# A change to a kernel

A Trainium2 kernel in raw Bass for eight cores. Each change is traced through the code before it is run; then its result is given, and at the end why.

## The inputs

From the reference program:

~~~python
D_MODEL = 1024
BATCH = 8
SEQ = 2048
DEPTH = 1
EPS = 1e-6
MLA_HEADS = 8
MLA_NOPE = 64
MLA_ROPE = 32
MLA_VDIM = 64
MLA_Q_RANK = 384
MLA_KV_RANK = 256
MLA_QK = MLA_NOPE + MLA_ROPE
MLA_WIDTH = MLA_HEADS * MLA_VDIM
ROPE_THETA = 10000.0
Q_BLOCK = 128
GLA_HEADS = 4
GLA_DK = D_MODEL // 2
GLA_DV = D_MODEL
GLA_HK = GLA_DK // GLA_HEADS
GLA_HV = GLA_DV // GLA_HEADS
GLA_GATE_RANK = 16
GLA_GATE_NORM = 16.0
GLA_CHUNK = 64
SPLITS = (MLA_Q_RANK, MLA_KV_RANK, MLA_ROPE, MLA_WIDTH,
          GLA_DK, GLA_DK, GLA_DV, GLA_GATE_RANK, GLA_DV,
          D_MODEL, D_MODEL)
D_IN = sum(SPLITS)
def setup_inputs(seed: int = 0) -> dict:
    key = jax.random.key(seed)
    ks = jax.random.split(key, 20)
    def w(k, shape, fan_in):
        return jax.random.normal(k, shape, jnp.float32) * fan_in ** -0.5
    def gain(k, shape):
        return 1.0 + 0.02 * jax.random.normal(k, shape, jnp.float32)
    x = jax.random.normal(ks[0], (BATCH, SEQ, D_MODEL), jnp.float32)
    positions = (jnp.arange(SEQ, dtype=jnp.int32)[None, :]
                 + jax.random.randint(ks[1], (BATCH, 1), 0, 64, dtype=jnp.int32))
    return {
        'x': x,
        'positions': positions,
        'g_in': gain(ks[2], (DEPTH, D_MODEL)),
        'w_in': w(ks[3], (DEPTH, D_MODEL, D_IN), D_MODEL),
        'g_q': gain(ks[4], (DEPTH, MLA_Q_RANK)),
        'w_uq': w(ks[5], (DEPTH, MLA_Q_RANK, MLA_HEADS * MLA_QK), MLA_Q_RANK),
        'g_kv': gain(ks[6], (DEPTH, MLA_KV_RANK)),
        'w_ukv': w(ks[7], (DEPTH, MLA_KV_RANK, MLA_HEADS * (MLA_NOPE + MLA_VDIM)), MLA_KV_RANK),
        'w_gla_gate': w(ks[8], (DEPTH, GLA_GATE_RANK, GLA_DK), GLA_GATE_RANK),
        'b_gla_gate': 0.01 * jax.random.normal(ks[9], (DEPTH, GLA_DK), jnp.float32),
        'g_gla': gain(ks[10], (DEPTH, GLA_HV)),
        'w_proj_mla': w(ks[11], (DEPTH, MLA_WIDTH, D_MODEL), MLA_WIDTH),
        'w_proj_gla': w(ks[12], (DEPTH, GLA_DV, D_MODEL), GLA_DV),
        'w_out': w(ks[13], (DEPTH, D_MODEL, D_MODEL), D_MODEL),
        'g_final': gain(ks[14], (D_MODEL,)),
    }
~~~

## The kernel

This version passes the check below. Parts that the changes do not touch are left out, as marked.

~~~python
import math
import numpy as np
import concourse.bass as bass
import concourse.mybir as mybir
from concourse.bass_utils import run_bass_kernel_spmd
F32 = mybir.dt.float32
BF16 = mybir.dt.bfloat16
I32 = mybir.dt.int32
AF = mybir.ActivationFunctionType
ALU = mybir.AluOpType
DSZ = {F32: 4, BF16: 2, I32: 4}
S = 2048
D = 1024
NT = 16
NC4 = 4
EPS = 1e-6
DIN = 6320
# ... lines 18 to 23 stand in the diff
TWO_PI = 2 * math.pi
C1 = 6.28125
C2 = TWO_PI - C1
class Arena:
# ... lines 28 to 31 left out
        self.views = {F32: self.t}
    def at(self, off, dtype, n):
        sz = DSZ[dtype]
        assert off % 4 == 0 and off + n * sz <= self.nbytes, ("SBUF arena overflow", off, n * sz, self.nbytes)
# ... lines 36 to 42 stand in the diff
class Banks:
    def __init__(self, nc):
        self.full = [nc.alloc_semaphore(f"bank{b}_full") for b in range(8)]
        self.drained = [nc.alloc_semaphore(f"bank{b}_drained") for b in range(8)]
        self.n_full = [0] * 8
        self.n_drained = [0] * 8
        self.of = {}
    def take(self, key, b, drains=1, fills=1):
        before = self.n_drained[b]
        self.n_full[b] += fills
        self.n_drained[b] += drains
        self.of[key] = (b, self.n_full[b], before, self.n_drained[b])
class Engine:
# ... lines 56 to 58 left out
    def wait_ge(self, sem, value):
        if value > self.seen.get(sem.name, 0):
            self.seen[sem.name] = value
            self.e.wait_ge(sem, value)
BLOCKS = ("qg", "kg", "vg0", "vg1", "zg0", "zg1", "zm", "wpm", "gm0", "gm1", "pg0", "gg0", "pg1", "gg1", "wo0", "wo1")
def r3(ap, a):
    return ap.rearrange("p (a b) -> p a b", a=a)
def k3(dram2d):
    return dram2d.rearrange("(kc p) n -> p kc n", p=128)
PIECES = {"lat": 8, "sm": 8, "X1": 3, "X2": 3, "q": 3, "k": 2, "v": 4, "qg": 8, "kg": 8}
def group(key):
# ... lines 70 to 100 stand in the diff
    out = []
    fill, done, cost, total = [], 0, 0.0, 1.0
    def weight(u):
        p, c, hh, k = units[u]
        return 0.6 + 0.6 if k == 2 * c + 1 else 1.0
    ends = [v for v, (p, c, hh, k) in enumerate(units) if k == 2 * c + 1]
    for u in range(len(units) + 5):
        if u < len(units):
            if u % UNITS == 0:
# ... lines 110 to 116 stand in the diff
                        groups += [("q", p + 1, c), mine.pop(0), ("k", p + 1, c), ("v", p + 1, c)]
                groups += mine
                out += fill[done:]
                fill, done, cost = [f for g in groups for f in group(g)], 0, 0.0
# ... lines 121 to 146 left out
def order_gla():
    zg = [("zg", m, c) for c in range(NC4) for m in range(8)]
    zm = [("zm", m, c) for m in range(4) for c in range(NC4)]
    groups = zg + zm
# ... lines 151 to 166 left out
    return out + groups[done:]
def order_merge():
    return [(which, m, c) for which in ("ym", "yg") for m in range(8) for c in range(NC4)]
def build_program():
    nc = bass.Bass("TRN2", target_bir_lowering=False)
# ... lines 172 to 179 stand in the diff
    wblk_d = din("w_blocks", [len(BLOCKS) * 128, 4096])
    gq_d = din("g_q", [128, 3])
    wuq_d = din("w_uq", [128, 3 * 768])
    gkv_d = din("g_kv", [128, 2])
    wukv_d = din("w_ukv", [128, 2 * 1024])
# ... lines 185 to 189 left out
    A = Arena(nc, 212736)
    psum = nc.alloc_psum_tensor("psum", [128, 4096], F32)
    psum_b = psum.bitcast(BF16)
    B = Banks(nc)
    def bank(i):
        return psum[:, i * 512:(i + 1) * 512]
    def bank2(i):
        return r3(psum[:, i * 512:(i + 2) * 512], 2)
    def bank_b(i):
        return psum_b[:, i * 1024:(i + 1) * 1024]
    hT = r3(A.tile(BF16, 8 * S), 8)
    slots = [A.tile(BF16, 4096) for _ in range(4)]
    off_oT = (A.top + 63) // 64 * 64
    oT = r3(A.tile(BF16, 4 * S), 4)
    junk = A.tile(BF16, D)
    ident_b = A.tile(BF16, 128)
    ident_f = A.tile(F32, 128)
    ones_b = A.tile(BF16, 128)
    maskb = A.tile(BF16, 128)
    mask01 = A.tile(BF16, 128)
    eps_t = A.tile(F32, 1)
    half_t = A.tile(F32, 1)
# ... lines 212 to 217 stand in the diff
    nbg_t = A.tile(F32, 4)
    dec = r3(A.tile(F32, 4 * NT), 4)
    posi = A.tile(I32, NT)
    posf = A.tile(F32, NT)
    freqrow = A.tile(F32, 16)
    st0 = A.tile(F32, 3 * NT)
# ... lines 224 to 226 left out
    o_Q, o_V, o_PT, o_rc, o_K = 0, 16384, 28672, 34816, 38912
    o_cq, o_ckv, o_QR, o_wuq, o_wukv, o_qg, o_kg, o_end = 55296, 67584, 75776, 83968, 88576, 92672, 109056, 125440
    assert base + o_end <= A.nbytes, (base + o_end, A.nbytes)
    def at(off, dtype, n):
        return A.at(base + off, dtype, n)
    Qall = r3(at(o_Q, BF16, 4 * S), 4)
    alr = at(o_Q, F32, S)[96:128, :]
    wga = at(o_Q + 8192, F32, 512)[96:128, :]
    V = [r3(at(o_V + 6144 * i, BF16, NT * 192), NT) for i in range(2)]
    PT = [r3(at(o_PT + 2048 * i, BF16, 1024), 2) for i in range(NPT)]
    rc = [at(o_rc + 2048 * i, F32, 512) for i in range(2)]
    Kall = r3(at(o_K, BF16, 4 * S), 4)
    cqT = r3(at(o_cq, BF16, 3 * S), 3)
    ckvT = r3(at(o_ckv, BF16, 2 * S), 2)
    QR = [at(o_QR + 4096 * i, BF16, S) for i in range(2)]
    wuq = r3(at(o_wuq, BF16, 3 * 768), 3)
    wukv = r3(at(o_wukv, BF16, 2 * 1024), 2)
    qgT = r3(at(o_qg, BF16, 4 * S), 4)
# ... lines 245 to 260 stand in the diff
    gC = [at(o_K + 8192 + 2048 * i, F32, 512) for i in range(2)]
    rmask = at(o_K + 12288, F32, 512)
    kstt = [r3(at(o_K + 14336 + 512 * i, BF16, 256), 2) for i in range(2)]
    junk2 = [at(o_K + 15360 + 512 * i, BF16, 256) for i in range(2)]
    zu = [at(o_K + 1024 * i, BF16, 512) for i in range(3)]
# ... lines 266 to 282 left out
    FRONT, ATTN, GATES, GLA, MERGE = order_front(), order_attention(), order_gates(), order_gla(), order_merge()
# ... lines 284 to 288 left out
    def block_of(u):
        p, c, hh, k = UN[u]
        return (p * NC4 + c) * 2 + hh
    def block_ends(u):
# ... lines 293 to 312 stand in the diff
        elif st[0] == "PV" and block_ends(st[1]):
            n = block_of(st[1])
            B.take(("O", n), 6 + n % 2, fills=0)
    evac = {}
    for st in GATES:
# ... lines 318 to 323 left out
    for st in GLA:
        if st[0] in ("zg", "zm"):
# ... lines 326 to 337 left out
    for n, st in enumerate(MERGE):
# ... lines 339 to 341 left out
        for hf in range(2):
            B.take(("f", t, hf), 4 + hf + 2 * (t % 2))
    sem = nc.alloc_semaphore
    d_cq = [sem(f"d_cq{j}") for j in range(3)]
    d_ckv, d_sm = sem("d_ckv"), sem("d_sm")
    d_slot = [sem(f"d_slot{i}") for i in range(5)]
    d_wuq, d_wukv = sem("d_wuq"), sem("d_wukv")
    n_loads = [0] * 5
    W = {}
    def load(name, slot, after, kcn=8):
# ... lines 352 to 365 left out
    load("gg0", 0, ("zm", 3, 3))
    load("pg1", 1, ("y", "ym", 7, 3))
    load("gg1", 2, ("g", "ym", 3, 3))
    wcq = [r3(slots[0][:, 1024 * j:1024 * (j + 1)], 8) for j in range(3)]
# ... lines 370 to 378 stand in the diff
    v_kr1, v_kr, v_qr = sem("v_kr1"), sem("v_kr"), sem("v_qr")
    d_k0 = [sem(f"d_k0_{c}") for c in range(NC4)]
    d_q0 = [sem(f"d_q0_{c}") for c in range(NC4)]
    d_k1 = sem("d_k1")
    d_q = [None] + [sem(f"d_q{p}") for p in range(1, 4)]
    p_pv, a_rln, a_rc = sem("p_pv"), sem("a_rln"), sem("a_rc")
    d_wga, d_gla = sem("d_wga"), sem("d_gla")
    a_gexp, a_gln, v_scan, a_dec, a_gB, a_gC = (
        sem("a_gexp"), sem("a_gln"), sem("v_scan"), sem("a_dec"), sem("a_gB"), sem("a_gC"))
    v_qmul, v_kmul = sem("v_qmul"), sem("v_kmul")
    v_kst, a_sbf, a_oss, g_oms, g_ors = sem("v_kst"), sem("a_sbf"), sem("a_oss"), sem("g_oms"), sem("g_ors")
    v_zm, g_wg, v_yu, v_mT = sem("v_zm"), sem("g_wg"), sem("v_yu"), sem("v_mT")
    d_gfin = sem("d_gfin")
    d_wout = [sem("d_wout0"), sem("d_wout1")]
    d_xf = [sem(f"d_xf{i}") for i in range(NXB)]
    a_fss, a_fln, a_frs, v_oo = sem("a_fss"), sem("a_fln"), sem("a_frs"), sem("v_oo")
    d_out = [sem("d_out0"), sem("d_out1")]
    def full(key):
        b, n, _, _ = B.of[key]
        return B.full[b], n
# ... lines 399 to 439 stand in the diff
        engine.dma_start(out=ggl_t, in_=ggla_d).then_inc(d_gla, 16)
        for p in range(1, 4):
            if p >= 2:
                e.wait_ge(p_pv, UNITS * (p - 1))
            for h in range(2 * p, 2 * p + 2):
                for hf in range(2):
                    engine.dma_start(out=Qall[64 + 16 * hf:80 + 16 * hf, h % 4, :], in_=QR[hf][16 * h:16 * h + 16, :]).then_inc(d_q[p], 16)
        e.wait_ge(*drained(LAST_OT))
        engine.dma_start(out=gfin_bc, in_=gfin_d.to_broadcast([128, D])).then_inc(d_gfin, 16)
        for t in range(NXB):
            engine.dma_start(out=xf[t], in_=x_d[t * 128:(t + 1) * 128, :]).then_inc(d_xf[t], 16)
        for t in range(NT):
            e.wait_ge(v_oo, t + 1)
            if t == NT - 1:
                engine.dma_start(out=out_d[t * 128:(t + 1) * 128, 0:512], in_=oout[t % 2][:, 0:512]).then_inc(d_out[t % 2], 16)
                e.wait_ge(v_oo, t + 2)
                engine.dma_start(out=out_d[t * 128:(t + 1) * 128, 512:D], in_=oout[t % 2][:, 512:D]).then_inc(d_out[t % 2], 16)
# ... lines 457 to 459 left out
            if u < NT:
                engine.dma_start(out=xf[u % NXB], in_=x_d[u * 128:(u + 1) * 128, :]).then_inc(d_xf[u % NXB], 16)
        for k in range(2):
            e.wait_ge(d_out[k], 16 * (NT // 2 + k))
    def pool_program(engine):
        e = Engine(engine)
        TT = engine.tensor_tensor
        def load_slot(name):
            slot, _, _, dst, src, after = W[name]
            if after is not None:
                e.wait_ge(*full(after))
            engine.dma_start(out=dst, in_=src).then_inc(d_slot[slot], 16)
        engine.iota(iota_i, [[1, 128]], base=0, channel_multiplier=-1).then_inc(g_const, 1)
        for j in range(16):
            fj = float(np.float32(10000.0) ** np.float32(-j / 16.0))
            engine.memset(freqrow[:, j:j + 1], fj).then_inc(g_const, 1)
        for j in range(3):
# ... lines 477 to 505 stand in the diff
            e.wait_ge(*drained(("lat", 3, j)))
# ... lines 507 to 514 stand in the diff
        e.wait_ge(d_gla, 32)
        engine.tensor_scalar(out=nbg_t, in0=nbg_t, scalar1=-1.0, scalar2=None, op0=ALU.mult).then_inc(g_gcon, 1)
        load_slot("zg0")
        load_slot("zg1")
# ... lines 519 to 521 left out
        engine.memset(r3(rmask, 4)[:, :, 0:1], 0.0).then_inc(g_gcon, 1)
        load_slot("zm")
        load_slot("wpm")
        for u in range(2 * NT):
            ss = ss4[u % 2]
# ... lines 527 to 529 left out
            engine.tensor_scalar(out=ss[:, 2:4], in0=ss[:, 0:2], scalar1=1.0 / 256, scalar2=EPS, op0=ALU.mult, op1=ALU.add).then_inc(g_oms, 1)
            e.wait_ge(g_oms, u + 1)
            TT(out=ss[:, 4:6], in0=ss[:, 2:4], in1=mhalf[:, 0:2], op=ALU.pow).then_inc(g_ors, 1)
        load_slot("gm1")
        e.wait_ge(*drained(LAST_OT))
        load_slot("pg0")
        load_slot("gg0")
        def gains(name):
            slot, n, w = W[name][0:3]
            e.wait_ge(d_slot[slot], 16 * n)
            for par in range(2):
                half = w.rearrange("p (k two) n -> p k two n", two=2)[:, :, par, :]
                engine.tensor_scalar(out=half, in0=half, scalar1=ggl_t[:, par:par + 1], scalar2=None, op0=ALU.mult).then_inc(g_wg, 1)
        gains("pg0")
        e.wait_ge(v_zm, 16)
        for hf in range(2):
            i = BLOCKS.index(("wo0", "wo1")[hf])
            engine.dma_start(out=woutb[:, hf, :], in_=wblk_d[i * 128:(i + 1) * 128, :]).then_inc(d_wout[hf], 16)
# ... lines 548 to 550 left out
    def pe_program(engine):
        e = Engine(engine)
        def bank_free(key):
            b, _, before, _ = B.of[key]
            e.wait_ge(B.drained[b], before)
            return b
        def evacuated(key):
            e.wait_ge(*drained(key))
        def weights(name):
            slot, n, w = W[name][0:3]
            e.wait_ge(d_slot[slot], 16 * n)
# ... lines 562 to 570 stand in the diff
                c = key[1]
                sl = slice(c * 512, (c + 1) * 512)
                if kind == "sm":
                    e.wait_ge(d_sm, 16)
                    w = wsm[:, k, :]
                elif key[2] < 3:
                    e.wait_ge(d_cq[key[2]], 16)
                    w = wcq[key[2]][:, k, :]
# ... lines 579 to 585 stand in the diff
                c = key[1]
                c0 = 512 if kind == "X1" else 640
                e.wait_ge(v_w, 3)
# ... lines 589 to 592 left out
            elif kind == "q":
                _, p, c = key
# ... lines 595 to 599 left out
            elif kind == "k":
                _, p, c = key
# ... lines 602 to 606 left out
            elif kind == "v":
                _, p, c = key
# ... lines 609 to 616 left out
            else:
                _, l, c = key
# ... lines 619 to 624 left out
        for st in FRONT:
            if st[0] == "rtr":
                _, g, idx = st
                e.wait_ge(v_const, 2)
                e.wait_ge(a_sin, 2 * (g // 2) + idx + 1)
                b = bank_free(st)
                for k in range(4):
# ... lines 632 to 651 stand in the diff
                mm = engine.matmul(bank(b), lhsT=ones_b, rhs=sq[n_ones % 4], start=(j in (0, 3)), stop=(j in (2, 4)))
                n_ones += 1
                mm.then_inc(B.full[b] if j in (2, 4) else p_ones, 1)
        for st in ATTN:
            if st[0] == "S":
                u = st[1]
                p, c, hh, k2 = UN[u]
# ... lines 659 to 666 stand in the diff
                else:
                    e.wait_ge(d_q[p], 64)
                for m in range(2):
# ... lines 670 to 699 left out
        for st in GATES:
            if st[0] == "vg":
                _, t, hp = st
# ... lines 703 to 713 left out
        for st in GLA:
# ... lines 715 to 767 left out
        for st in MERGE:
            which, m, c = st
            sl = slice(c * 512, (c + 1) * 512)
# ... lines 771 to 789 left out
        for t in range(NT):
            e.wait_ge(v_mT, 28 + t // 4 + 1)
            for hf in range(2):
                e.wait_ge(d_wout[hf], 16)
# ... lines 794 to 797 left out
    def act_program(engine):
        e = Engine(engine)
        def filled(key):
            e.wait_ge(*full(key))
            return B.of[key][0]
# ... lines 803 to 816 stand in the diff
                for idx in range(2):
# ... lines 818 to 830 stand in the diff
                        e.wait_ge(*full(("norm", cc, jj)))
                    else:
# ... lines 833 to 856 stand in the diff
                dst = V[0][:, 4 * c:4 * c + 4, :].rearrange("p t (s e) -> p t s e", s=3)[:, :, 0:3:2, :]
                engine.activation(out=dst, in_=bank(b).rearrange("p (t s e) -> p t s e", t=4, s=2), func=AF.Copy).then_inc(B.drained[b], 1)
        for st in ATTN:
            if st[0] == "S":
# ... lines 861 to 868 left out
                engine.activation(out=PT[u % NPT][:, :, n0:512], in_=bank2(b)[:, :, n0:512], func=AF.Exp, scale=SCALE).then_inc(B.drained[b], 1)
# ... lines 870 to 887 left out
        for st in GATES:
            if st[0] == "vg" and evac[st] == "act":
                _, t, hp = st
                b = filled(st)
                engine.activation(out=vg[:, t, hp * 512:(hp + 1) * 512], in_=bank(b), func=AF.Copy).then_inc(B.drained[b], 1)
            elif st[0] == "gexp":
                _, c, l = st
# ... lines 895 to 916 left out
        for st in GLA:
# ... lines 918 to 950 left out
        for n, st in enumerate(MERGE):
# ... lines 952 to 973 left out
    def dve_program(engine):
        e = Engine(engine)
        def filled(key):
            e.wait_ge(*full(key))
            return B.of[key][0]
        def evacuated(key):
            e.wait_ge(*drained(key))
        TT, TS, STT, CP = engine.tensor_tensor, engine.tensor_scalar, engine.scalar_tensor_tensor, engine.tensor_copy
# ... lines 982 to 984 left out
        CP(out=ident_b, in_=ident_f).then_inc(v_const, 1)
# ... lines 986 to 989 left out
        CP(out=posf, in_=posi).then_inc(v_ang, 1)
        e.wait_ge(v_ang, 1)
        TT(out=r3(ang[0][:, 0:256], NT), in0=posf.unsqueeze(2).to_broadcast([128, NT, 16]), in1=freqrow.unsqueeze(1).to_broadcast([128, NT, 16]), op=ALU.mult).then_inc(v_ang, 1)
# ... lines 993 to 997 left out
        CP(out=ang[3], in_=ang_i[2]).then_inc(v_ang, 1)
        e.wait_ge(v_ang, 5)
        STT(out=ang[1], in0=ang[3], scalar=-C1, in1=ang[0], op0=ALU.mult, op1=ALU.add).then_inc(v_ang, 1)
        e.wait_ge(v_ang, 6)
        STT(out=ang[0], in0=ang[3], scalar=-C2, in1=ang[1], op0=ALU.mult, op1=ALU.add).then_inc(v_ang, 1)
# ... lines 1003 to 1006 left out
        TT(out=ang[1], in0=ang[0], in1=ang[2], op=ALU.add).then_inc(v_ang, 1)
        e.wait_ge(v_ang, 9)
        TT(out=ang[0], in0=ang[1], in1=ang[3], op=ALU.add).then_inc(v_ang, 1)
        e.wait_ge(v_ang, 10)
        TS(out=ang[1], in0=ang[0], scalar1=math.pi, scalar2=-math.pi, op0=ALU.min, op1=ALU.max).then_inc(v_ang, 1)
        def piece_done(key):
            kind = key[0]
            if kind == "X2":
                c = key[1]
                sl = slice(c * 512, (c + 1) * 512)
                for idx in range(2):
                    evacuated(("rtr", c, idx))
                if c > 0:
                    e.wait_ge(v_qr, 2 * c)
                b = filled(("X1", c))
                TT(out=ropet[0], in0=bank(b), in1=cosT[:, sl], op=ALU.mult)
                TT(out=ropet[3], in0=bank(b), in1=sinT[:, sl], op=ALU.mult).then_inc(B.drained[b], 1)
                b = filled(("X2", c))
                TT(out=ropet[1], in0=bank(b), in1=sinT[:, sl], op=ALU.mult)
                TT(out=ropet[2], in0=bank(b), in1=cosT[:, sl], op=ALU.mult).then_inc(B.drained[b], 1)
                evacuated(("X1", c))
                evacuated(("X2", c))
                TT(out=QR[0][:, sl], in0=ropet[0], in1=ropet[1], op=ALU.subtract).then_inc(v_qr, 1)
                TT(out=QR[1][:, sl], in0=ropet[2], in1=ropet[3], op=ALU.add).then_inc(v_qr, 1)
            elif kind in ("q", "k"):
                _, p, c = key
                sl = slice(c * 512, (c + 1) * 512)
                if p >= 2:
                    e.wait_ge(p_pv, UNITS * (p - 1))
                dst = Qall if kind == "q" else Kall
                i = 2 * (p % 2)
                b = filled(key)
                CP(out=dst[0:64, i, sl], in_=bank(b)[0:64, :])
                CP(out=dst[0:64, i + 1, sl], in_=bank(b)[64:128, :]).then_inc(B.drained[b], 1)
            elif kind == "v":
                _, p, c = key
                e.wait_ge(g_vones, 1 + p % 2)
                if p >= 2:
                    e.wait_ge(p_pv, UNITS * (p - 1))
                b = filled(key)
                dst = V[p % 2][:, 4 * c:4 * c + 4, :].rearrange("p t (s e) -> p t s e", s=3)[:, :, 0:3:2, :]
                CP(out=dst, in_=bank(b).rearrange("p (t s e) -> p t s e", t=4, s=2)).then_inc(B.drained[b], 1)
            elif kind in ("qg", "kg"):
                _, l, c = key
                b = filled(key)
                dst = qgT if kind == "qg" else kgT
                CP(out=dst[:, l, c * 512:(c + 1) * 512], in_=bank(b)).then_inc(B.drained[b], 1)
        for st in FRONT:
            if st[0] == "rtr":
# ... lines 1056 to 1104 stand in the diff
                p, c, hh, k2 = UN[ENDS[n_o]]
                vlo, slo = (0, 64) if hh == 0 else (64, 0)
                b = B.of["O", n_o][0]
                e.wait_ge(a_rc, n_o + 1)
                TT(out=oT[vlo:vlo + 64, p, c * 512:(c + 1) * 512], in0=bank(b)[vlo:vlo + 64, :], in1=rc[n_o % 2][slo:slo + 64, :], op=ALU.mult).then_inc(B.drained[b], 1)
# ... lines 1110 to 1112 left out
        for st in GATES:
            if st[0] == "vg" and evac[st] == "dve":
                _, t, hp = st
                b = filled(st)
                CP(out=vg[:, t, hp * 512:(hp + 1) * 512], in_=bank(b)).then_inc(B.drained[b], 1)
            elif st[0] == "scan":
                _, c, l = st
                j = 4 * c + l
                e.wait_ge(a_gln, j + 1)
                engine.tensor_tensor_scan(out=gA[j % 2], data0=rmask, data1=gB[j % 2], initial=0.0, op0=ALU.mult, op1=ALU.add).then_inc(v_scan, 1)
            elif st[0] == "gmul":
                _, c, l = st
                j = 4 * c + l
                sl = slice(c * 512, (c + 1) * 512)
# ... lines 1127 to 1133 left out
        for st in GLA:
            if st[0] == "zm":
                _, m, c = st
                evacuated(st)
                sl = oT[:, m, c * 512:(c + 1) * 512]
# ... lines 1139 to 1186 left out
        for n, st in enumerate(MERGE):
# ... lines 1188 to 1221 left out
def kernel(x, positions, g_in, w_in, g_q, w_uq, g_kv, w_ukv, w_gla_gate, b_gla_gate,
# ... lines 1223 to 1226 left out
    w_in = f(w_in).reshape(D, DIN)
    w_small = np.zeros((D, 128), np.float32)
# ... lines 1229 to 1233 left out
    wuq = f(w_uq).reshape(384, 8, 96)
    wuq = np.concatenate([wuq[:, :, 0:64].reshape(384, 512), wuq[:, :, 64:80].reshape(384, 128), wuq[:, :, 80:96].reshape(384, 128)], axis=1)
    wukv = f(w_ukv).reshape(256, 8, 2, 64).transpose(0, 2, 1, 3).reshape(256, 1024)
    wpm, wpg, wo = f(w_proj_mla).reshape(512, D), f(w_proj_gla).reshape(D, D), f(w_out).reshape(D, D)
    def rows(w):
        k, n = w.shape
        return np.ascontiguousarray(w.reshape(k // 128, 128, n).transpose(1, 0, 2).reshape(128, k // 128 * n))
    wide = lambda c0: w_in[:, c0:c0 + 512]
    blocks = {"qg": wide(C_QG), "kg": wide(C_KG), "vg0": wide(C_VG), "vg1": wide(C_VG + 512), "zg0": wide(C_ZG), "zg1": wide(C_ZG + 512),
              "zm": wide(C_ZM), "wpm": wpm, "gm0": wide(C_GM), "gm1": wide(C_GM + 512), "pg0": wpg[:, 0:512], "pg1": wpg[:, 512:1024],
# ... lines 1244 to 1250 stand in the diff
        "g_kv": col(g_kv, 2), "w_ukv": rows(wukv),
        "w_gla_gate": f(w_gla_gate).reshape(16, 512), "b_gla_gate": col(b_gla_gate, 4),
        "g_gla": col(g_gla, 2),
        "g_final": f(g_final).reshape(1, D),
    }
    if "nc" not in _NC_CACHE:
        _NC_CACHE["nc"] = build_program()
    nc = _NC_CACHE["nc"]
    in_maps = []
# ... lines 1260 to 1265 stand in the diff
    _NC_CACHE["last"] = res
    return np.stack([np.asarray(r["out"], dtype=np.float32) for r in res.results], axis=0)
~~~

## The check

Each version is built for the chip and then run in the instruction-level simulator with its race detector on. The run must end, and the outputs must be finite and agree with the reference within bounds. A version can fail by a data race, a semaphore race, a deadlock, NaN or inf, wrong values, a read of memory that it has not written, or a refusal by the build. The simulator fills memory that was never written with NaN and refuses most reads of bytes that still belong to an earlier tile.

## Change 1, to the kernel above

~~~diff
--- before.py
+++ after.py
@@ -18,6 +18,7 @@
 C_CQ, C_CKV, C_KR, C_ZM, C_QG, C_KG, C_VG, C_ALR, C_ZG, C_GM, C_GG = (
     0, 384, 640, 672, 1184, 1696, 2208, 3232, 3248, 4272, 5296)
 NXB = 4
+NXS = 6
 NPT = 3
 UNITS = 40
 SCALE = 96.0 ** -0.5
@@ -36,7 +37,8 @@
         if dtype not in self.views:
             self.views[dtype] = self.t.bitcast(dtype)
         return self.views[dtype][:, off // sz: off // sz + n]
-    def tile(self, dtype, n, align=64):
+    def tile(self, dtype, n):
+        align = 64 if n * DSZ[dtype] >= 64 else 16
         off = (self.top + align - 1) // align * align
         self.top = off + n * DSZ[dtype]
         return self.at(off, dtype, n)
@@ -70,31 +72,37 @@
     n = PIECES[key[0]]
     return [("F", key, k) for k in range(n)]
 def order_front():
-    def quarters(c):
-        q0 = group(("lat", c, 0))
-        if c > 0:
-            q0 += group(("k", 0, c - 1)) + group(("v", 0, c - 1))
-        q0 += group(("lat", c, 1)) + [("ones", c, 0)]
-        q1 = group(("lat", c, 2)) + [("ones", c, 1)] + group(("lat", c, 3))
-        q2 = [("ones", c, 2)] + group(("lat", c, 4)) + [("ones", c, 3)] + group(("sm", c)) + [("ones", c, 4)]
-        q3 = group(("q", 0, c)) + group(("X1", c)) + group(("X2", c)) if c < 3 else []
-        return [q0, q1, q2, q3]
-    beside = {0: [("sin", 1)], 1: [("rtr", 0, 0), ("rtr", 0, 1)],
-              2: [("rtr", 1, 0), ("rtr", 1, 1), ("rtr", 2, 0), ("rtr", 2, 1)], 3: [("rtr", 3, 0), ("rtr", 3, 1)]}
-    out = [("xs", 0), ("xn", 0), ("xs", 1), ("sin", 0)]
-    for t in range(NT):
-        if t + 1 < NT:
-            out.append(("xn", t + 1))
-        out += [("xt", t), ("xc", t)]
-        out += quarters(t // 4 - 1)[t % 4] if t >= 4 else beside[t]
-        if t + 2 < NT:
-            out.append(("xs", t + 2))
-    for part in quarters(3):
-        out += part
+    out = [("xs", t) for t in range(4)] + [("sin", 0), ("sin", 1)]
+    for c in range(NC4):
+        q, k, v, x1, x2, sm = ("q", 0, c - 1), ("k", 0, c - 1), ("v", 0, c - 1), ("X1", c - 1), ("X2", c - 1), ("sm", c)
+        first = 0 < c < 3
+        xs = [("xs", t) for t in range(4 * c + 4, 4 * c + 8) if t < NT]
+        out += [("rs", c), ("diag", c), ("rsb", c)]
+        for kc in range(8):
+            out += [("h", c, kc)] + [("F", ("lat", c, j), kc) for j in range(3)]
+            if c == 0 and kc % 2 == 1:
+                out += [("rtr", kc // 2, 0), ("rtr", kc // 2, 1)]
+        if first:
+            out += group(x1) + group(x2) + [("rope", c - 1)]
+        out += [("sq", c, 0), ("sq", c, 1), ("sq", c, 2), ("ones", c, 0), ("ones", c, 1)]
+        for kc in range(8):
+            out += [("F", ("lat", c, j), kc) for j in (3, 4)]
+            if kc == 1:
+                out.append(("ones", c, 2))
+        out += xs[0:1] + [("norm", c, 2), ("nlat", c, 2)] + group(sm) + [("kr", c)]
+        out += xs[1:3]
+        if first:
+            out += group(q) + [("ev", q)]
+        out += [("sq", c, 3), ("sq", c, 4)] + xs[3:4]
+        if first:
+            out += group(k) + [("ev", k)]
+        out += [("ones", c, 3), ("ones", c, 4), ("norm", c, 4), ("nlat", c, 4), ("alr", c)]
+        if first:
+            out += group(v) + [("ev", v)]
     return out
 def attention_units():
     return [(p, c, hh, k) for p in range(4) for c in range(NC4) for hh in range(2) for k in range(2 * c + 2)]
-N_QKG = (6, 7, 7, 12)
+N_QKG = (5, 7, 8, 12)
 def order_attention():
     units = attention_units()
     qkg = [(w, l, c) for c in range(NC4) for l in range(4) for w in ("qg", "kg")]
@@ -110,7 +118,8 @@
                 p = u // UNITS
                 groups = []
                 if p == 0:
-                    groups += [("X1", 3), ("X2", 3), ("q", 0, 3), ("k", 0, 3), ("v", 0, 3)]
+                    for c in range(2, NC4):
+                        groups += [("X1", c), ("X2", c), ("q", 0, c), ("k", 0, c), ("v", 0, c)]
                 mine = [qkg.pop(0) for _ in range(N_QKG[p])]
                 if p + 1 < 4:
                     for c in range(NC4):
@@ -172,8 +181,9 @@
     def din(name, shape, dt=F32):
         return nc.dram_tensor(name, shape, dt, kind="ExternalInput").ap()
     x_d = din("x", [S, D])
+    xT_d = din("x_by_channel", [NC4 * 128, 8 * 512])
     pos_d = din("pos", [128, NT], I32)
-    gin_d = din("g_in", [1, D])
+    gin_d = din("g_in", [128, 8])
     wcq_d = din("w_cq", [128, 3 * 1024])
     wckv_d = din("w_ckv", [128, 8 * 256])
     wsm_d = din("w_small", [128, 8 * 128])
@@ -212,6 +222,8 @@
     mhalf = A.tile(F32, 2)
     lnq_t = A.tile(F32, 1)
     sign_t = A.tile(F32, 1)
+    ones_f = A.tile(F32, 128)
+    gin_t = A.tile(F32, 8)
     gq_t = A.tile(F32, 3)
     gkv_t = A.tile(F32, 2)
     ggl_t = A.tile(F32, 2)
@@ -245,16 +257,16 @@
     kgT = r3(at(o_kg, BF16, 4 * S), 4)
     cosT = A.at(off_oT, F32, S)
     sinT = A.at(off_oT + 8192, F32, S)
-    rep = [at(o_Q + 8192, F32, S), at(o_K + 8192, F32, S)]
     ang = [at(o_QR + 2048 * i, F32, 512) for i in range(4)]
     ang_i = [at(o_QR + 2048 * i, I32, 512) for i in range(4)]
     sq = [at(o_V + 6144 + 1024 * i, BF16, 512) for i in range(4)]
     rtmp = [at(o_V + 10240 + 2048 * i, F32, 512) for i in range(4)]
     krope = at(o_rc, BF16, S)
+    diag = at(o_kg + 8192, F32, 512)
     krt = [slots[i].bitcast(F32)[:, 1536:2048] for i in range(2)]
-    xs = [at(o_qg + 4096 * i, F32, D) for i in range(NXB)]
-    xn = [at(o_kg + 2048 * i, BF16, D) for i in range(2)]
-    gin_bc = at(o_kg + 4096, F32, D)
+    rep = [at(o_qg, F32, S), at(o_qg + 8192, F32, S)]
+    xs = [at(off, F32, D) for off in (o_kg, o_kg + 4096, o_Q + 8192, o_Q + 12288, o_K + 8192, o_K + 12288)]
+    xT = [r3(A.at(32768 + 2 * 8192, F32, 4096), 8), r3(at(o_qg, F32, 4096), 8)]
     ropet = [at(o_kg + 8192 + 2048 * i, F32, 512) for i in range(4)]
     gA = [at(o_K + 2048 * i, F32, 512) for i in range(2)]
     gB = [at(o_K + 4096 + 2048 * i, F32, 512) for i in range(2)]
@@ -293,20 +305,24 @@
         p, c, hh, k = UN[u]
         return k == 2 * c + 1
     n_misc = 0
+    IN_FRONT = [st[1] for st in FRONT if st[0] == "F" and st[2] == 0]
     for st in FRONT + ATTN:
-        if st[0] == "xt":
-            B.take(st, 2)
-        elif st[0] == "rtr":
-            B.take(st, n_misc % 2)
-            n_misc += 1
+        if st[0] == "rtr":
+            B.take(st, (1, 5, 6, 7)[(2 * st[1] + st[2]) % 4])
+        elif st[0] == "rsb":
+            B.take(st, 0)
         elif st[0] == "ones" and st[2] in (0, 3):
-            B.take(("norm",) + (st[1], (2, 4)[st[2] // 3]), n_misc % 2)
-            n_misc += 1
+            B.take(("norm",) + (st[1], (2, 4)[st[2] // 3]), st[2] // 3)
         elif st[0] == "F" and st[2] == 0:
-            if st[1][0] == "lat":
-                B.take(st[1], 3 + st[1][2])
+            key = st[1]
+            if key[0] == "lat":
+                B.take(key, (2, 3, 4, 6, 7)[key[2]])
+            elif key[0] == "sm":
+                B.take(key, 5, drains=2)
+            elif key in IN_FRONT:
+                B.take(key, {"X1": 5, "X2": 1, "q": 1, "k": 0, "v": 5}[key[0]])
             else:
-                B.take(st[1], n_misc % 2)
+                B.take(key, n_misc % 2)
                 n_misc += 1
         elif st[0] == "S":
             B.take(st, 2 + 2 * (st[1] % 2))
@@ -370,9 +386,10 @@
     wckv = r3(slots[1][:, 0:2048], 8)
     wsm = r3(slots[1][:, 2048:3072], 8)
     g_const, v_const, g_vones, g_gcon = sem("g_const"), sem("v_const"), sem("g_vones"), sem("g_gcon")
-    d_xs = [sem(f"d_xs{i}") for i in range(NXB)]
-    d_gin, d_pos, d_small = sem("d_gin"), sem("d_pos"), sem("d_small")
-    a_xss, g_xms, g_xrs, v_xn = sem("a_xss"), sem("g_xms"), sem("g_xrs"), sem("v_xn")
+    d_xs = [sem(f"d_xs{i}") for i in range(NXS)]
+    d_xT = [[sem(f"d_xT{i}_{k}") for k in range(4)] for i in range(2)]
+    d_pos, d_small = sem("d_pos"), sem("d_small")
+    a_xss, g_xms, g_xrs, v_diag, v_h = sem("a_xss"), sem("g_xms"), sem("g_xrs"), sem("v_diag"), sem("v_h")
     v_ang, a_sin = sem("v_ang"), sem("a_sin")
     a_sq, p_ones, a_lln, a_lrs = sem("a_sq"), sem("p_ones"), sem("a_lln"), sem("a_lrs")
     v_w = sem("v_w")
@@ -399,41 +416,55 @@
     def drained(key):
         b, _, _, after = B.of[key]
         return B.drained[b], after
+    def read_once(key):
+        b, _, before, _ = B.of[key]
+        return B.drained[b], before + 1
     LAST_O = [("O", 30), ("O", 31)]
     LAST_OT = ("ot", 2 * NT - 1)
     def sp_program(engine):
         e = Engine(engine)
         def load_x(t):
-            engine.dma_start(out=xs[t % NXB], in_=x_d[t * 128:(t + 1) * 128, :]).then_inc(d_xs[t % NXB], 16)
+            if t >= NXS:
+                e.wait_ge(a_xss, t - NXS + 1)
+            engine.dma_start(out=xs[t % NXS], in_=x_d[t * 128:(t + 1) * 128, :]).then_inc(d_xs[t % NXS], 16)
+        def load_xT(c):
+            if c >= 2:
+                e.wait_ge(*drained(("rsb", c - 2)))
+            elif c == 1:
+                for idx in range(2):
+                    e.wait_ge(*full(("rtr", 3, idx)))
+            for k in range(4):
+                engine.dma_start(out=xT[c % 2][:, 2 * k:2 * k + 2, :], in_=r3(xT_d[c * 128:(c + 1) * 128, k * 1024:(k + 1) * 1024], 2)).then_inc(d_xT[c % 2][k], 16)
         engine.dma_start(out=posi, in_=pos_d).then_inc(d_pos, 16)
-        load_x(0)
-        engine.dma_start(out=gin_bc, in_=gin_d.to_broadcast([128, D])).then_inc(d_gin, 16)
-        for t in range(1, NXB):
+        for t in range(4):
             load_x(t)
+        engine.dma_start(out=gin_t, in_=gin_d).then_inc(d_small, 16)
         engine.dma_start(out=gq_t, in_=gq_d).then_inc(d_small, 16)
         engine.dma_start(out=gkv_t, in_=gkv_d).then_inc(d_small, 16)
-        for t in range(NXB, NT):
-            e.wait_ge(v_xn, t - NXB + 1)
-            load_x(t)
+        load_xT(0)
+        for c in range(1, NC4):
+            for t in range(4 * c, 4 * c + 4):
+                load_x(t)
+            load_xT(c)
         for c in range(NC4):
             sl = slice(c * 512, (c + 1) * 512)
             e.wait_ge(v_kr, c + 1)
             for hf in range(2):
                 engine.dma_start(out=Kall[64 + 16 * hf:80 + 16 * hf, 0:2, sl], in_=krope[32 * hf:32 * hf + 16, sl].unsqueeze(1).to_broadcast([16, 2, 512])).then_inc(d_k0[c], 16)
-            if c < 3:
+            if c < 2:
                 e.wait_ge(v_qr, 2 * c + 2)
                 for h in range(2):
                     for hf in range(2):
                         engine.dma_start(out=Qall[64 + 16 * hf:80 + 16 * hf, h, sl], in_=QR[hf][16 * h:16 * h + 16, sl]).then_inc(d_q0[c], 16)
-        e.wait_ge(*full(("rtr", 3, 0)))
-        e.wait_ge(*full(("rtr", 3, 1)))
+        e.wait_ge(a_xss, NT)
         for hf in range(2):
             engine.dma_start(out=Kall[64 + 16 * hf:80 + 16 * hf, 2:4, :], in_=krope[32 * hf:32 * hf + 16, :].unsqueeze(1).to_broadcast([16, 2, S])).then_inc(d_k1, 16)
-        e.wait_ge(v_qr, 8)
-        sl = slice(3 * 512, 4 * 512)
-        for h in range(2):
-            for hf in range(2):
-                engine.dma_start(out=Qall[64 + 16 * hf:80 + 16 * hf, h, sl], in_=QR[hf][16 * h:16 * h + 16, sl]).then_inc(d_q0[3], 16)
+        for c in range(2, NC4):
+            e.wait_ge(v_qr, 2 * c + 2)
+            sl = slice(c * 512, (c + 1) * 512)
+            for h in range(2):
+                for hf in range(2):
+                    engine.dma_start(out=Qall[64 + 16 * hf:80 + 16 * hf, h, sl], in_=QR[hf][16 * h:16 * h + 16, sl]).then_inc(d_q0[c], 16)
         e.wait_ge(g_gcon, 1)
         engine.dma_start(out=wga[16:32, :], in_=wgg_d).then_inc(d_wga, 16)
         engine.dma_start(out=nbg_t, in_=bgg_d).then_inc(d_gla, 16)
@@ -477,29 +508,29 @@
             engine.dma_start(out=slots[0][:, 1024 * j:1024 * (j + 1)], in_=wcq_d[:, 1024 * j:1024 * (j + 1)]).then_inc(d_cq[j], 16)
         engine.memset(eps_t, EPS).then_inc(g_const, 1)
         engine.memset(ones_b, 1.0).then_inc(g_const, 1)
+        engine.memset(ones_f, 1.0).then_inc(g_const, 1)
         engine.memset(mhalf, -0.5).then_inc(g_const, 1)
         engine.memset(lnq_t, math.log(128.0 ** -0.5)).then_inc(g_const, 1)
         engine.memset(sign_t, 1.0).then_inc(g_const, 1)
-        e.wait_ge(g_const, 22)
+        e.wait_ge(g_const, 23)
         engine.memset(sign_t[0:16, :], -1.0).then_inc(g_const, 1)
         engine.memset(V[0][:, :, 64:128], 1.0).then_inc(g_vones, 1)
+        engine.dma_start(out=slots[1][:, 0:2048], in_=wckv_d).then_inc(d_ckv, 16)
+        engine.dma_start(out=slots[1][:, 2048:3072], in_=wsm_d).then_inc(d_sm, 16)
         for st in FRONT:
-            if st == ("xt", 0):
-                engine.dma_start(out=slots[1][:, 0:2048], in_=wckv_d).then_inc(d_ckv, 16)
-                engine.dma_start(out=slots[1][:, 2048:3072], in_=wsm_d).then_inc(d_sm, 16)
-            elif st == ("xt", 2):
-                engine.dma_start(out=wuq, in_=r3(wuq_d, 3)).then_inc(d_wuq, 16)
-                engine.dma_start(out=wukv, in_=r3(wukv_d, 2)).then_inc(d_wukv, 16)
-            elif st == ("xt", 11):
-                load_slot("qg")
-                load_slot("kg")
-            elif st[0] == "xs":
-                t = st[1]
-                ss, ms, rs = (st0[:, 3 * t + k:3 * t + k + 1] for k in range(3))
-                e.wait_ge(a_xss, t + 1)
+            if st[0] == "rs":
+                c = st[1]
+                ss, ms, rs = (st0[:, NT * k + 4 * c:NT * k + 4 * c + 4] for k in range(3))
+                e.wait_ge(a_xss, 4 * c + 4)
                 engine.tensor_scalar(out=ms, in0=ss, scalar1=1.0 / D, scalar2=EPS, op0=ALU.mult, op1=ALU.add).then_inc(g_xms, 1)
-                e.wait_ge(g_xms, t + 1)
-                TT(out=rs, in0=ms, in1=mhalf[:, 0:1], op=ALU.pow).then_inc(g_xrs, 1)
+                e.wait_ge(g_xms, c + 1)
+                TT(out=rs, in0=ms, in1=mhalf[:, 0:1].to_broadcast([128, 4]), op=ALU.pow).then_inc(g_xrs, 1)
+                if c == 0:
+                    engine.dma_start(out=wuq, in_=r3(wuq_d, 3)).then_inc(d_wuq, 16)
+                    engine.dma_start(out=wukv, in_=r3(wukv_d, 2)).then_inc(d_wukv, 16)
+        e.wait_ge(*drained(("rsb", 2)))
+        load_slot("qg")
+        load_slot("kg")
         e.wait_ge(v_kr, 4)
         e.wait_ge(*full(("norm", 3, 4)))
         for j in range(5):
@@ -507,8 +538,7 @@
         engine.memset(V[1][:, :, 64:128], 1.0).then_inc(g_vones, 1)
         load_slot("vg0")
         load_slot("vg1")
-        e.wait_ge(*full(("rtr", 3, 0)))
-        e.wait_ge(*full(("rtr", 3, 1)))
+        e.wait_ge(a_xss, NT)
         e.wait_ge(g_vones, 2)
         engine.memset(wga, 0.0).then_inc(g_gcon, 1)
         e.wait_ge(g_gcon, 1)
@@ -562,9 +592,11 @@
             return w
         def last_of(key, mm):
             mm.then_inc(full(key)[0], 1)
-        def hT_ready(c):
-            for t in range(4 * c, 4 * c + 4):
-                evacuated(("xt", t))
+        def h_ready(c, kc):
+            if kc < 7:
+                e.wait_ge(v_h, 7 * c + kc + 1)
+            else:
+                evacuated(("rsb", c))
         def piece(key, k):
             kind = key[0]
             if kind in ("lat", "sm"):
@@ -579,7 +611,7 @@
                 else:
                     e.wait_ge(d_ckv, 16)
                     w = wckv[:, k, (key[2] - 3) * 128:(key[2] - 2) * 128]
-                hT_ready(c)
+                h_ready(c, k)
                 b = bank_free(key)
                 mm = engine.matmul(bank(b), lhsT=w, rhs=hT[:, k, sl], start=(k == 0), stop=(k == 7))
             elif kind in ("X1", "X2"):
@@ -632,20 +664,18 @@
                     t = 4 * g + k
                     mm = engine.transpose(out=bank(b)[:, k * 128:(k + 1) * 128], in_=rep[idx][:, t * 128:(t + 1) * 128], identity=ident_f)
                 last_of(st, mm)
-            elif st[0] == "xt":
-                t = st[1]
-                e.wait_ge(v_xn, t + 1)
+            elif st[0] == "rsb":
+                e.wait_ge(g_const, 24)
+                e.wait_ge(v_diag, st[1] + 1)
                 b = bank_free(st)
-                for kc in range(8):
-                    mm = engine.transpose(out=bank_b(b)[:, kc * 128:(kc + 1) * 128], in_=xn[t % 2][:, kc * 128:(kc + 1) * 128], identity=ident_b)
-                last_of(st, mm)
+                last_of(st, engine.matmul(bank(b), lhsT=ones_f, rhs=diag, start=True, stop=True))
             elif st[0] == "F":
                 piece(st[1], st[2])
             elif st[0] == "ones":
                 _, c, j = st
                 fin = ("norm", c, 2 if j < 3 else 4)
                 b = B.of[fin][0]
-                e.wait_ge(g_const, 23)
+                e.wait_ge(g_const, 24)
                 e.wait_ge(a_sq, 5 * c + j + 1)
                 if j in (0, 3):
                     bank_free(fin)
@@ -659,8 +689,7 @@
                 i = (2 * p + hh) % 4
                 b = bank_free(st)
                 if u < 2:
-                    for j in range(3):
-                        evacuated(("lat", 3, j))
+                    evacuated((("lat", 3, 1), ("sm", 3))[u])
                 evacuated(("q", p, c))
                 if p == 0:
                     e.wait_ge(d_q0[c], 64)
@@ -803,14 +832,14 @@
         def evacuated(key):
             e.wait_ge(*drained(key))
         e.wait_ge(v_const, 4)
-        e.wait_ge(g_const, 23)
+        e.wait_ge(g_const, 24)
         n_sq = 0
         for st in FRONT:
             if st[0] == "xs":
                 t = st[1]
-                e.wait_ge(d_xs[t % NXB], 16 * (t // NXB + 1))
+                e.wait_ge(d_xs[t % NXS], 16 * (t // NXS + 1))
                 e.wait_ge(a_xss, t)
-                engine.activation(out=junk, in_=xs[t % NXB], func=AF.Square, accum_out=st0[:, 3 * t:3 * t + 1]).then_inc(a_xss, 1)
+                engine.activation(out=junk, in_=xs[t % NXS], func=AF.Square, accum_out=st0[:, t:t + 1]).then_inc(a_xss, 1)
             elif st[0] == "sin":
                 e.wait_ge(v_ang, 11)
                 half = st[1]
@@ -818,13 +847,9 @@
                     src = r3(ang[1][:, idx * 256 + half * 128:idx * 256 + half * 128 + 128], 8).unsqueeze(2).to_broadcast([128, 8, 8, 16])
                     dst = rep[idx][:, half * 1024:(half + 1) * 1024].rearrange("p (t h f) -> p t h f", t=8, h=8)
                     engine.activation(out=dst, in_=src, func=AF.Sin).then_inc(a_sin, 1)
-            elif st[0] == "xc":
-                t = st[1]
-                b = filled(("xt", t))
-                engine.activation(out=hT[:, :, t * 128:(t + 1) * 128], in_=r3(bank_b(b), 8), func=AF.Copy).then_inc(B.drained[b], 1)
-            elif st[0] == "F" and st[1][0] == "lat" and st[2] == 7:
-                _, c, j = st[1]
-                b = filled(st[1])
+            elif st[0] == "sq":
+                _, c, j = st
+                b = filled(("lat", c, j))
                 if n_sq >= 4:
                     cc, jj = divmod(n_sq - 4, 5)
                     if jj in (2, 4):
@@ -833,24 +858,29 @@
                         e.wait_ge(p_ones, 3 * cc + (0, 1, 1, 2, 2)[jj] + 1)
                 engine.activation(out=sq[n_sq % 4], in_=bank(b), func=AF.Square).then_inc(a_sq, 1)
                 n_sq += 1
-            elif st[0] == "ones" and st[2] in (2, 4):
+            elif st[0] == "norm":
                 _, c, j = st
-                b = filled(("norm", c, j))
+                b = filled(st)
                 i = 0 if j == 2 else 2
                 engine.activation(out=rtmp[i], in_=bank(b), func=AF.Ln, scale=1.0 / (384.0 if j == 2 else 256.0), bias=eps_t).then_inc(B.drained[b], 1)
-                evacuated(("norm", c, j))
+                evacuated(st)
                 if c > 0:
                     for jj in range(3) if j == 2 else range(3, 5):
                         evacuated(("lat", c - 1, jj))
                 engine.activation(out=rtmp[i + 1], in_=rtmp[i], func=AF.Exp, scale=-0.5).then_inc(a_lrs, 1)
-            elif st[0] == "F" and st[1][0] == "q" and st[2] == 2:
-                _, p, c = st[1]
+            elif st[0] == "alr":
+                c = st[1]
+                b = filled(("sm", c))
+                e.wait_ge(*read_once(("sm", c)))
+                engine.activation(out=alr[:, c * 512:(c + 1) * 512], in_=bank(b)[0:32, :], func=AF.Copy).then_inc(B.drained[b], 1)
+            elif st[0] == "ev" and st[1][0] in ("q", "k"):
+                kind, p, c = st[1]
                 sl = slice(c * 512, (c + 1) * 512)
                 b = filled(st[1])
                 for h in range(2):
-                    op = engine.activation(out=Qall[0:64, h, sl], in_=bank(b)[64 * h:64 * h + 64, :], func=AF.Copy)
+                    op = engine.activation(out=(Qall if kind == "q" else Kall)[0:64, h, sl], in_=bank(b)[64 * h:64 * h + 64, :], func=AF.Copy)
                 op.then_inc(B.drained[b], 1)
-            elif st[0] == "F" and st[1][0] == "v" and st[2] == 3:
+            elif st[0] == "ev":
                 _, p, c = st[1]
                 e.wait_ge(g_vones, 1)
                 b = filled(st[1])
@@ -1056,49 +1086,51 @@
                 _, g, idx = st
                 b = filled(st)
                 CP(out=(sinT, cosT)[idx][:, g * 512:(g + 1) * 512], in_=bank(b)).then_inc(B.drained[b], 1)
-            elif st[0] == "xn":
-                t = st[1]
-                rs = st0[:, 3 * t + 2:3 * t + 3]
-                e.wait_ge(d_gin, 16)
-                e.wait_ge(g_xrs, t + 1)
-                if t >= 2:
-                    filled(("xt", t - 2))
-                STT(out=xn[t % 2], in0=xs[t % NXB], scalar=rs, in1=gin_bc, op0=ALU.mult, op1=ALU.mult).then_inc(v_xn, 1)
-            elif st[0] == "ones" and st[2] in (2, 4):
+            elif st[0] == "diag":
+                c = st[1]
+                e.wait_ge(g_xrs, c + 1)
+                if c >= 2:
+                    e.wait_ge(v_qr, 2 * c - 2)
+                elif c == 1:
+                    filled(("rsb", 0))
+                rs = st0[:, 2 * NT + 4 * c:2 * NT + 4 * c + 4]
+                TT(out=r3(diag, 4), in0=ident_f.unsqueeze(1).to_broadcast([128, 4, 128]), in1=rs.unsqueeze(2).to_broadcast([128, 4, 128]), op=ALU.mult).then_inc(v_diag, 1)
+            elif st[0] == "h":
+                _, c, kc = st
+                e.wait_ge(d_small, 48)
+                e.wait_ge(d_xT[c % 2][kc // 2], 16 * (c // 2 + 1))
+                b = filled(("rsb", c))
+                op = STT(out=hT[:, kc, c * 512:(c + 1) * 512], in0=xT[c % 2][:, kc, :], scalar=gin_t[:, kc:kc + 1], in1=bank(b), op0=ALU.mult, op1=ALU.mult)
+                op.then_inc(v_h if kc < 7 else B.drained[b], 1)
+            elif st[0] == "nlat":
                 _, c, j = st
-                if (c, j) == (0, 2):
-                    e.wait_ge(d_small, 32)
+                e.wait_ge(a_lrs, 2 * c + (1 if j == 2 else 2))
+                for jj in range(3) if j == 2 else range(3, 5):
+                    dst = (cqT[:, jj, :] if jj < 3 else ckvT[:, jj - 3, :])[:, c * 512:(c + 1) * 512]
+                    b = filled(("lat", c, jj))
+                    TT(out=dst, in0=bank(b), in1=rtmp[1 if j == 2 else 3], op=ALU.mult).then_inc(B.drained[b], 1)
+                if (c, j) == (0, 4):
                     e.wait_ge(d_wuq, 16)
                     for k in range(3):
                         TS(out=wuq[:, k, :], in0=wuq[:, k, :], scalar1=gq_t[:, k:k + 1], scalar2=None, op0=ALU.mult).then_inc(v_w, 1)
                     e.wait_ge(d_wukv, 16)
                     for k in range(2):
                         TS(out=wukv[:, k, :], in0=wukv[:, k, :], scalar1=gkv_t[:, k:k + 1], scalar2=None, op0=ALU.mult).then_inc(v_w, 1)
-                e.wait_ge(a_lrs, 2 * c + (1 if j == 2 else 2))
-                for jj in range(3) if j == 2 else range(3, 5):
-                    dst = (cqT[:, jj, :] if jj < 3 else ckvT[:, jj - 3, :])[:, c * 512:(c + 1) * 512]
-                    b = filled(("lat", c, jj))
-                    TT(out=dst, in0=bank(b), in1=rtmp[1 if j == 2 else 3], op=ALU.mult).then_inc(B.drained[b], 1)
-            elif st[0] == "F" and st[2] == PIECES[st[1][0]] - 1:
-                key = st[1]
-                if key[0] in ("lat", "q", "v"):
-                    pass
-                elif key[0] == "sm":
-                    c = key[1]
-                    sl = slice(c * 512, (c + 1) * 512)
-                    b = filled(key)
-                    if c > 0:
-                        e.wait_ge(v_kr, c)
-                    for idx in range(2):
-                        evacuated(("rtr", c, idx))
-                    CP(out=alr[:, sl], in_=bank(b)[0:32, :])
-                    TT(out=krt[0][0:48, :], in0=bank(b)[0:48, :], in1=cosT[0:48, sl], op=ALU.mult).then_inc(v_kr1, 1)
-                    TT(out=krt[1][0:48, :], in0=bank(b)[64:112, :], in1=sinT[64:112, sl], op=ALU.mult).then_inc(B.drained[b], 1)
-                    e.wait_ge(v_kr1, c + 1)
-                    evacuated(key)
-                    STT(out=krope[0:48, sl], in0=krt[1][0:48, :], scalar=sign_t[0:48, :], in1=krt[0][0:48, :], op0=ALU.mult, op1=ALU.add).then_inc(v_kr, 1)
-                else:
-                    piece_done(key)
+            elif st[0] == "kr":
+                c = st[1]
+                sl = slice(c * 512, (c + 1) * 512)
+                b = filled(("sm", c))
+                if c > 0:
+                    e.wait_ge(v_kr, c)
+                for idx in range(2):
+                    evacuated(("rtr", c, idx))
+                TT(out=krt[0][0:48, :], in0=bank(b)[0:48, :], in1=cosT[0:48, sl], op=ALU.mult).then_inc(v_kr1, 1)
+                TT(out=krt[1][0:48, :], in0=bank(b)[64:112, :], in1=sinT[64:112, sl], op=ALU.mult).then_inc(B.drained[b], 1)
+                e.wait_ge(v_kr1, c + 1)
+                e.wait_ge(*read_once(("sm", c)))
+                STT(out=krope[0:48, sl], in0=krt[1][0:48, :], scalar=sign_t[0:48, :], in1=krt[0][0:48, :], op0=ALU.mult, op1=ALU.add).then_inc(v_kr, 1)
+            elif st[0] == "rope":
+                piece_done(("X2", st[1]))
         for st in ATTN:
             if st[0] == "scale":
                 n_o = st[1]
@@ -1244,7 +1276,7 @@
               "gg0": wide(C_GG), "gg1": wide(C_GG + 512), "wo0": wo[:, 0:512], "wo1": wo[:, 512:1024]}
     col = lambda a, k: np.ascontiguousarray(f(a).reshape(k, 128).T)
     shared = {
-        "g_in": f(g_in).reshape(1, D), "w_small": rows(w_small), "w_ckv": rows(w_in[:, C_CKV:C_CKV + 256]),
+        "g_in": col(g_in, 8), "w_small": rows(w_small), "w_ckv": rows(w_in[:, C_CKV:C_CKV + 256]),
         "w_cq": np.concatenate([rows(w_in[:, C_CQ + 128 * j:C_CQ + 128 * (j + 1)]) for j in range(3)], axis=1),
         "w_blocks": np.concatenate([rows(blocks[name]) for name in BLOCKS], axis=0),
         "g_q": col(g_q, 3), "w_uq": rows(wuq),
@@ -1260,6 +1292,7 @@
     for b in range(8):
         m = dict(shared)
         m["x"] = x[b]
+        m["x_by_channel"] = np.ascontiguousarray(x[b].reshape(NC4, 512, 8, 128).transpose(0, 3, 2, 1).reshape(NC4 * 128, 8 * 512))
         m["pos"] = np.ascontiguousarray(positions[b].reshape(NT, 128).T)
         in_maps.append(m)
     res = run_bass_kernel_spmd(nc, in_maps, core_ids=list(range(8)))
~~~

### Trace

1. Hunks in order.
   - `NXS = 6`; `Arena.tile` aligns to 16 bytes below 64 bytes.
   - `order_front` is rebuilt; `N_QKG` becomes (5,7,8,12); the p=0 fill takes c=2 and 3.
   - DRAM `x_by_channel` is added, `g_in` becomes [128,8], and tiles `ones_f`, `gin_t` are new.
   - `diag`, `rep`, `xs` and `xT` are placed; `xn` and `gin_bc` go.
   - Banks are remapped: rtr 1/5/6/7, rsb 0, norm 0/1, lat 2/3/4/6/7, sm 5 with two drains.
   - Semaphores `d_xT`, `v_diag`, `v_h` and helper `read_once` are added.
   - The SP loads, Pool `rs`, PE `rsb` and S waits, ACT `sq/norm/alr/ev`, DVE `diag/h/nlat/kr/rope` and host layout follow.

2. Space. Junk ends at 83968 and `mask01` at 85504. Then eps 85504, half 85520, mhalf 85536, lnq 85552, sign 85568, `ones_f` 85632 to 86144, `gin_t` to 86176, gq 86176, gkv 86192, ggl 86208, nbg 86224 to 86240, dec 86272 to 86528, posi, posf and freqrow to 86720, `st0` to 86912. The old end was 86720. The assertion allows base up to 212736 − 125440 = 87296. The tiles of lines 224-226 are not printed, so the sum cannot be completed. The 16-byte alignment also shrinks any small ones there.

3. Values. `x_by_channel` is (c, channel within kc, kc, token), matching `xT[c % 2][:, kc, :]`. `gin_t` is [p, kc]. `diag[k, 128t+j]` is `ident[k,j]*rs[k,t]`, and the product with `ones_f` puts `rs[j,t]` on every partition at column 128t+j. `h` forms x·gain·rs. The STT has one PSUM input, which the Trainium skill's PSUM page allows for VectorE. `st0` columns t, 16+t, 32+t fit 48.

4. `g_const`: iota 1, freqrow 16, then six memsets give 23, which the Pool wait names; the negative `sign_t` makes 24. ACT and PE wait 24. DVE's `kr` reads `sign_t` after `filled(("rsb", c))`, whose matmul followed the 24 wait. That is ordered whatever lines 982-989 hold.

5. `xs` slots. Load t=6 waits `a_xss` 1, t=15 waits 10. ACT reads t=15 at `d_xs[3]` ≥ 48, the third load there (3, 9, 15). One load per slot is in flight. Is there a cycle in SP? Loads 4 and 5 need nothing, 6 and 7 need `a_xss` 1 and 2, and `load_xT(1)` needs both rtr(3), which need only chunk 0. Loads 8 to 11 need up to 6, supplied by xs 4 and 5 in iteration 0. `load_xT(2)` needs rsb 0 drained; loads 12 to 15 need up to 10, from iteration 1. No cycle.

6. `xT[0]` covers bytes 49152 to 65536, slots 2 and 3. Chunk 2 overwrites after `drained(("rsb", 0))`, raised by h(0,7), the last read. Pool loads qg and kg after rsb 2 is drained. The slots given to those names lie in unprinted lines, but the order there covers slots 2 and 3. `xT[1]` shares bytes with `rep`; full rtr(3,0) and rtr(3,1) follow the last transpose reads, since matmuls complete in program order. Later `qgT` writes are on DVE after its own h(3,7).

7. `diag` and `ropet[0]` share o_kg+8192. diag(1) follows `filled(("rsb", 0))`; rope(0) follows h(1), hence rsb 1 complete; diag(2) waits `v_qr` 2; diag(3) waits 4. Both sides close. Attention's rope 2 and 3 come after DVE's h(3). `kgT` rows l=2,3 reach `ropet`: the p=0 five are qg0, kg0, qg1, kg1, qg2, so no such kg write precedes rope 3.

8. Moved waits. Kall slots 2,3 hold xs 4 and 5; the d_k1 DMA and `wga` now wait `a_xss` 16. Qall slots 2,3 hold xs 2 and 3, and d_q[1] follows on SP. DVE's later Kall and Qall writes follow diag(3), itself behind `g_xrs` 4 and so `a_xss` 16.

9. Banks. Bank 0 goes rsb c, norm(c,2), k(c−1), rsb(c+1), each with `bank_free`. Bank 1 goes X2, q, norm(c,4). Bank 5 goes X1, sm, v; X1 drains in rope before sm. Rtr 2 reuses 1 and 5 after DVE copies; lat 3 and 4 follow rtr 3 on 6 and 7. Could ACT's `alr` and DVE's `kr` read bank 5 together? `read_once` asks for before+1, raised only by the second DVE TT, and the first is earlier in the same queue. They do not overlap. ACT `sq` reads of lat precede `a_lrs`, which `nlat` awaits.

10. Squares. For n_sq=4, ACT waits p_ones 1, already issued on PE; sq(1,0) waits p_ones 2; n_sq=6 waits the full norm(0,2). PE consumes in the order 0,1,2,3,4. No cycle.

11. Attention start. S(0) writes banks 2 and 3: `bank_free` covers lat(3,0), the explicit wait lat(3,1). S(1) writes 4 and 5: lat(3,2) and sm(3), the last user of 5. But the old loop also waited for lat(3,2) at u=0, and PT[0] is the same bytes as rtmp[1] (o_V+12288 = 28672), which nlat(3,2) reads. Can exp 0 overwrite it early? ACT passes `alr(3)` first, which waits for `kr(3)`, queued on DVE behind nlat(3,2). VectorE is strict FIFO by the Trainium skill's PSUM page, and a completed later TT follows the earlier read. It closes. PT[2] equals rtmp[3], read by nlat(3,4); the removed loop covered only j below 3, so that ordering, in lines 861-868 or elsewhere, was not removed here.

12. `alr` consumers: PE at u=1 waits `evacuated(("sm", 3))`, both drains, which includes the last ACT copy and so all earlier ones.

13. Fill. p=0 has 30+36+40 = 106 pieces over weight about 41.6. c=2 units start at u=12 needing 15 pieces against about 32 emitted by proportion; c=3 at u=24 needs 30 against about 60. The pacing lines are partly unprinted, but the margin is wide. SP's DMA for chunks 2 and 3 waits `v_qr` 6 and 8, produced by those ropes. N_QKG sums to 32, all of qg and kg.

14. Weights. `d_small` 48 counts gin, gq, gkv. `wuq` scaling moved to nlat(0,4), before X1 in iteration 1, which waits `v_w` 3. V[1]'s memset still waits for norm(3,4) and all five lat 3.

15. No fault remains in the printed lines. The riskiest access is exp 0 into PT[0] over rtmp[1], closed by `e.wait_ge(*read_once(("sm", c)))` on ACT. Unprinted tiles in the space sum and unprinted attention lines leave some risk; the forecast is that it passes.

Verdict before the run: it passes the check (chance of passing: 78 in 100).

### Result

The version passed the check. It also gave the right result on a Trainium2 chip.

## Why change 1 passed

A near version failed with a data race:

~~~text
PsumBankConflict: PSUM bank conflict (core 0): Activation READ(psum) and the earlier DVE READ(psum) both use PSUM bank 5, partitions 0-31, and nothing orders them: the earlier instruction is DVE instruction #37 and engine Activation is only synchronized with DVE instructions through #33.
Prior Instruction I-6460 : DVE TensorTensor out=[dt.float32@arena_set+9728:[[53184, 48], [1, 512]]] in=[dt.float32@psum_set+2560:[[4096, 48], [1, 512]], dt.float32@arena_set+16384:[[53184, 48], [1, 512]]] op=AluOpType.mult  update:S[v_kr1]++1
[cut]
~~~

From that version to this one:

~~~diff
--- before.py
+++ after.py
@@ -417,4 +417,7 @@
         b, _, _, after = B.of[key]
         return B.drained[b], after
+    def read_once(key):
+        b, _, before, _ = B.of[key]
+        return B.drained[b], before + 1
     LAST_O = [("O", 30), ("O", 31)]
     LAST_OT = ("ot", 2 * NT - 1)
@@ -869,4 +872,5 @@
                 c = st[1]
                 b = filled(("sm", c))
+                e.wait_ge(*read_once(("sm", c)))
                 engine.activation(out=alr[:, c * 512:(c + 1) * 512], in_=bank(b)[0:32, :], func=AF.Copy).then_inc(B.drained[b], 1)
             elif st[0] == "ev" and st[1][0] in ("q", "k"):
@@ -1124,5 +1128,5 @@
                 TT(out=krt[1][0:48, :], in0=bank(b)[64:112, :], in1=sinT[64:112, sl], op=ALU.mult).then_inc(B.drained[b], 1)
                 e.wait_ge(v_kr1, c + 1)
-                evacuated(("sm", c))
+                e.wait_ge(*read_once(("sm", c)))
                 STT(out=krope[0:48, sl], in0=krt[1][0:48, :], scalar=sign_t[0:48, :], in1=krt[0][0:48, :], op0=ALU.mult, op1=ALU.add).then_inc(v_kr, 1)
             elif st[0] == "rope":
~~~

The weakest place is bank 5, where `sm` is read by two engines: DVE's `kr` and ACT's `alr`. The skill's PSUM page decides the case: two engines must not access one bank × quadrant at once, reads against reads included.

The near version's message names this pair. Its DVE instruction updates `v_kr1`, so it is the first TT of `kr`, reading `bank(b)[0:48, :]` at PSUM element 2560, which is bank 5. Its partner is an Activation read; by bank and partitions 0-31 it is `alr`'s copy of `bank(b)[0:32, :]`. There ACT waited only for the fill, `filled(("sm", c))`, which both readers share, so nothing ordered the two reads.

The line that keeps it right is `e.wait_ge(*read_once(("sm", c)))` on ACT. It asks for `before + 1` on bank 5's drained count. Only the second TT of `kr` can raise that, because ACT's own increment comes after the wait. The first TT stands earlier in DVE's FIFO queue.

The same fact makes `read_once` sound ahead of the STT: the count reached is the second TT's write of `krt[1]`. With the STT edit but without the ACT wait, ACT's increment could have met that count; that mix was not run.

The trace in hindsight. The forecast was right. Step 9 decided it: it asked whether `alr` and `kr` could read bank 5 together and closed it with `before+1`. Step 15 ranked PT[0] over rtmp[1] as riskiest, relying on the same ACT wait; the near version failed on bank 5 instead.

One number is off. Step 13 says "about 60" pieces by u=24; the weight is 24 + 6 × 0.2 = 25.2 of 41.6, so about 64 of 106. The margin only grows.

Left-out lines carried the space total in step 2, the slots of qg and kg in step 6, PT[2] over rtmp[3] in step 11 and the pacing in step 13. The pass settles the space, and shows no reported fault in the others.

To carry over. When a change gives one PSUM bank's readers to two engines, check that one engine waits for the other's last read, since a shared wait on the fill leaves the two reads unordered. Then check that only the intended increment can meet that count.
